# Merge phase: head-group sums of squares folded on the Vector engine, reduced in another PSUM bank, and moved behind the first output projection

A Trainium2 kernel in raw Bass, reviewed for correctness before it was run.

## The reference

~~~python
import jax
import jax.numpy as jnp
from jax import lax
import numpy as np
D_MODEL = 1024
BATCH = 1
SEQ = 512
DEPTH = 1
DEC_BATCH = 8
DEC_SEQ = 16
PAST_LEN = 512
CHUNK = 64
Q_BLOCK = 128
MIX_WIDTH = D_MODEL
SB_HEADS = 8
SB_HEAD_DIM = MIX_WIDTH // 2 // SB_HEADS
SB_WIDTH = SB_HEADS * SB_HEAD_DIM
MLA_HEADS = 8
MLA_NOPE_DIM = 64
MLA_ROPE_DIM = 32
MLA_V_DIM = (MIX_WIDTH - SB_WIDTH) // MLA_HEADS
MLA_WIDTH = MLA_HEADS * MLA_V_DIM
MLA_Q_RANK = 384
MLA_KV_RANK = 256
MLA_QK_DIM = MLA_NOPE_DIM + MLA_ROPE_DIM
MLA_SCALE = MLA_QK_DIM ** -0.5
ROPE_BASE = 10000.0
IN_SPLITS = (SB_WIDTH, 2 * SB_WIDTH, 3 * SB_WIDTH,
             3 * SB_WIDTH + MLA_Q_RANK, 3 * SB_WIDTH + MLA_Q_RANK + MLA_KV_RANK)
IN_WIDTH = 3 * SB_WIDTH + MLA_Q_RANK + MLA_KV_RANK + MLA_ROPE_DIM
PEER_HEADS = 8
PEER_N_KEYS = 128
PEER_N_EXPERTS = PEER_N_KEYS * PEER_N_KEYS
PEER_KEY_DIM = 256
PEER_HALF = PEER_KEY_DIM // 2
PEER_TOPK = 16
PEER_TOKEN_BLOCK = 256
ADA_SCALE = 0.5
NORM_EPS = 1e-6
kernel_name = 'sb_mla_peer_streaming_encoder_step'
def rmsnorm(x, g):
    xf = x.astype(jnp.float32)
    y = xf * lax.rsqrt(jnp.mean(xf * xf, axis=-1, keepdims=True) + NORM_EPS)
    return (y * g.astype(jnp.float32)).astype(x.dtype)
def rope(x, pos):
    half = x.shape[-1] // 2
    inv = ROPE_BASE ** (-jnp.arange(half, dtype=jnp.float32) / half)
    ang = pos.astype(jnp.float32)[:, None] * inv[None, :]
    shape = (1, pos.shape[0]) + (1,) * (x.ndim - 3) + (half,)
    cos = jnp.cos(ang).reshape(shape)
    sin = jnp.sin(ang).reshape(shape)
    x1 = x[..., :half].astype(jnp.float32)
    x2 = x[..., half:].astype(jnp.float32)
    return jnp.concatenate([x1 * cos - x2 * sin, x2 * cos + x1 * sin], axis=-1).astype(x.dtype)
def stick_breaking_block(q, k, v, q_pos, k_pos):
    z = jnp.einsum('bqhd,bkhd->bhqk', q, k).astype(jnp.float32) * (SB_HEAD_DIM ** -0.5)
    valid = k_pos[None, :] < q_pos[:, None]
    log_keep = jnp.where(valid, jax.nn.log_sigmoid(-z), 0.0)
    tail = lax.cumsum(log_keep, axis=3, reverse=True) - log_keep
    a = jnp.where(valid, jnp.exp(jax.nn.log_sigmoid(z) + tail), 0.0)
    return jnp.einsum('bhqk,bkhd->bqhd', a.astype(v.dtype), v)
def chunk_causal_softmax(s, q_pos, k_pos):
    visible = (k_pos[None, :] // CHUNK) <= (q_pos[:, None] // CHUNK)
    return jax.nn.softmax(jnp.where(visible, s.astype(jnp.float32) * MLA_SCALE, -jnp.inf), axis=-1)
def peer(h, w_peer_q, sub_keys_1, sub_keys_2, u_experts, v_experts):
    B, T, D = h.shape
    x = h.reshape(B * T, D)
    n = x.shape[0]
    q = (x @ w_peer_q).reshape(n, PEER_HEADS, 2, PEER_HALF)
    s1 = jnp.einsum('nhk,ek->nhe', q[:, :, 0], sub_keys_1).astype(jnp.float32)
    s2 = jnp.einsum('nhk,ek->nhe', q[:, :, 1], sub_keys_2).astype(jnp.float32)
    v1, i1 = lax.top_k(s1, PEER_TOPK)
    v2, i2 = lax.top_k(s2, PEER_TOPK)
    cand_s = (v1[..., :, None] + v2[..., None, :]).reshape(n, PEER_HEADS, PEER_TOPK * PEER_TOPK)
    cand_i = (i1[..., :, None] * PEER_N_KEYS + i2[..., None, :]).reshape(n, PEER_HEADS, PEER_TOPK * PEER_TOPK)
    top_s, top_j = lax.top_k(cand_s, PEER_TOPK)
    idx = jnp.take_along_axis(cand_i, top_j, axis=-1)
    gate = jax.nn.softmax(top_s, axis=-1)
    n_pad = (-n) % PEER_TOKEN_BLOCK
    nb = (n + n_pad) // PEER_TOKEN_BLOCK
    xb = jnp.pad(x, ((0, n_pad), (0, 0))).reshape(nb, PEER_TOKEN_BLOCK, D)
    ib = jnp.pad(idx, ((0, n_pad), (0, 0), (0, 0))).reshape(nb, PEER_TOKEN_BLOCK, PEER_HEADS, PEER_TOPK)
    gb = jnp.pad(gate, ((0, n_pad), (0, 0), (0, 0))).reshape(nb, PEER_TOKEN_BLOCK, PEER_HEADS, PEER_TOPK)
    def token_block(args):
        xt, it, gt = args
        u = u_experts[it]
        act = jax.nn.gelu(jnp.einsum('td,thkd->thk', xt, u).astype(jnp.float32), approximate=False) * gt
        return jnp.einsum('thk,thkd->td', act.astype(xt.dtype), v_experts[it])
    out = lax.map(token_block, (xb, ib, gb)).reshape(nb * PEER_TOKEN_BLOCK, D)[:n]
    return out.reshape(B, T, D)
def hybrid_layer(x, c, pos, past, w_ada, b_ada, g_mix_pre, g_mix_post, g_ffn_pre, g_ffn_post,
                 w_in, g_q_lat, g_kv_lat, w_uq, w_uk, w_uv, g_sb_out, g_mla_out, w_out,
                 w_peer_q, sub_keys_1, sub_keys_2, u_experts, v_experts):
    B, T, _ = x.shape
    ada = jax.nn.silu(c) @ w_ada + b_ada
    sh1, sc1, gt1, sh2, sc2, gt2 = jnp.split(ada[:, None, :], 6, axis=-1)
    h = rmsnorm(x, g_mix_pre) * (1 + sc1) + sh1
    sb_q, sb_k, sb_v, q_lat, ckv, krope = jnp.split(h @ w_in, IN_SPLITS, axis=-1)
    sb_q = sb_q.reshape(B, T, SB_HEADS, SB_HEAD_DIM)
    sb_k = sb_k.reshape(B, T, SB_HEADS, SB_HEAD_DIM)
    sb_v = sb_v.reshape(B, T, SB_HEADS, SB_HEAD_DIM)
    q = (rmsnorm(q_lat, g_q_lat) @ w_uq).reshape(B, T, MLA_HEADS, MLA_QK_DIM)
    q_nope = q[..., :MLA_NOPE_DIM]
    q_rope = rope(q[..., MLA_NOPE_DIM:], pos)
    ckv = rmsnorm(ckv, g_kv_lat)
    krope = rope(krope, pos)
    if past is None:
        k_nope = jnp.einsum('btc,chn->bthn', ckv, w_uk)
        v_mla = jnp.einsum('btc,chv->bthv', ckv, w_uv)
        sb_parts, mla_parts = [], []
        for i in range(T // Q_BLOCK):
            lo, hi = i * Q_BLOCK, (i + 1) * Q_BLOCK
            qp, kp = pos[lo:hi], pos[:hi]
            sb_parts.append(stick_breaking_block(sb_q[:, lo:hi], sb_k[:, :hi], sb_v[:, :hi], qp, kp))
            s = (jnp.einsum('bqhn,bkhn->bhqk', q_nope[:, lo:hi], k_nope[:, :hi])
                 + jnp.einsum('bqhr,bkr->bhqk', q_rope[:, lo:hi], krope[:, :hi]))
            p = chunk_causal_softmax(s, qp, kp)
            mla_parts.append(jnp.einsum('bhqk,bkhv->bqhv', p.astype(v_mla.dtype), v_mla[:, :hi]))
        sb_o = jnp.concatenate(sb_parts, axis=1)
        mla_o = jnp.concatenate(mla_parts, axis=1)
    else:
        c_sb_k, c_sb_v, c_ckv, c_krope = past
        kp = jnp.arange(c_sb_k.shape[1] + T)
        all_sb_k = jnp.concatenate([c_sb_k, sb_k], axis=1)
        all_sb_v = jnp.concatenate([c_sb_v, sb_v], axis=1)
        sb_o = stick_breaking_block(sb_q, all_sb_k, all_sb_v, pos, kp)
        all_ckv = jnp.concatenate([c_ckv, ckv], axis=1)
        all_kr = jnp.concatenate([c_krope, krope], axis=1)
        q_abs = jnp.einsum('bthn,chn->bthc', q_nope, w_uk)
        s = (jnp.einsum('bqhc,bkc->bhqk', q_abs, all_ckv)
             + jnp.einsum('bqhr,bkr->bhqk', q_rope, all_kr))
        p = chunk_causal_softmax(s, pos, kp)
        o_lat = jnp.einsum('bhqk,bkc->bqhc', p.astype(all_ckv.dtype), all_ckv)
        mla_o = jnp.einsum('bqhc,chv->bqhv', o_lat, w_uv)
    merged = jnp.concatenate([rmsnorm(sb_o.reshape(B, T, SB_WIDTH), g_sb_out),
                              rmsnorm(mla_o.reshape(B, T, MLA_WIDTH), g_mla_out)], axis=-1)
    x = x + gt1 * rmsnorm(merged @ w_out, g_mix_post)
    h2 = rmsnorm(x, g_ffn_pre) * (1 + sc2) + sh2
    f = peer(h2, w_peer_q, sub_keys_1, sub_keys_2, u_experts, v_experts)
    x = x + gt2 * rmsnorm(f, g_ffn_post)
    return x, (sb_k, sb_v, ckv, krope)
def setup_inputs(seed: int = 0) -> dict:
    key = jax.random.key(seed)
    ks = iter(jax.random.split(key, 40))
    f32 = jnp.float32
    def nrm(shape, scale):
        return jax.random.normal(next(ks), shape, f32) * scale
    def gain(shape):
        return 1.0 + 0.02 * jax.random.normal(next(ks), shape, f32)
    L, D = DEPTH, D_MODEL
    return {
        'x_prompt': nrm((BATCH, SEQ, D), 1.0),
        'x_sample': nrm((DEC_BATCH, DEC_SEQ, D), 1.0),
        'c_prompt': nrm((BATCH, D), 1.0),
        'c_sample': nrm((DEC_BATCH, D), 1.0),
        'cache_sb_k': nrm((L, DEC_BATCH, PAST_LEN, SB_HEADS, SB_HEAD_DIM), 1.0),
        'cache_sb_v': nrm((L, DEC_BATCH, PAST_LEN, SB_HEADS, SB_HEAD_DIM), 1.0),
        'cache_mla_ckv': nrm((L, DEC_BATCH, PAST_LEN, MLA_KV_RANK), 1.0),
        'cache_mla_krope': nrm((L, DEC_BATCH, PAST_LEN, MLA_ROPE_DIM), 1.0),
        'w_ada': nrm((L, D, 6 * D), ADA_SCALE * D ** -0.5),
        'b_ada': nrm((L, 6 * D), 0.01),
        'g_mix_pre': gain((L, D)),
        'g_mix_post': gain((L, D)),
        'g_ffn_pre': gain((L, D)),
        'g_ffn_post': gain((L, D)),
        'w_in': nrm((L, D, IN_WIDTH), D ** -0.5),
        'g_q_lat': gain((L, MLA_Q_RANK)),
        'g_kv_lat': gain((L, MLA_KV_RANK)),
        'w_uq': nrm((L, MLA_Q_RANK, MLA_HEADS * MLA_QK_DIM), MLA_Q_RANK ** -0.5),
        'w_uk': nrm((L, MLA_KV_RANK, MLA_HEADS, MLA_NOPE_DIM), MLA_KV_RANK ** -0.5),
        'w_uv': nrm((L, MLA_KV_RANK, MLA_HEADS, MLA_V_DIM), MLA_KV_RANK ** -0.5),
        'g_sb_out': gain((L, SB_WIDTH)),
        'g_mla_out': gain((L, MLA_WIDTH)),
        'w_out': nrm((L, MIX_WIDTH, D), MIX_WIDTH ** -0.5),
        'w_peer_q': nrm((L, D, PEER_HEADS * PEER_KEY_DIM), D ** -0.5),
        'sub_keys_1': nrm((L, PEER_N_KEYS, PEER_HALF), PEER_HALF ** -0.5),
        'sub_keys_2': nrm((L, PEER_N_KEYS, PEER_HALF), PEER_HALF ** -0.5),
        'u_experts': nrm((L, PEER_N_EXPERTS, D), D ** -0.5),
        'v_experts': nrm((L, PEER_N_EXPERTS, D), 1.0),
    }
def reference(x_prompt, x_sample, c_prompt, c_sample, cache_sb_k, cache_sb_v, cache_mla_ckv,
              cache_mla_krope, w_ada, b_ada, g_mix_pre, g_mix_post, g_ffn_pre, g_ffn_post,
              w_in, g_q_lat, g_kv_lat, w_uq, w_uk, w_uv, g_sb_out, g_mla_out, w_out,
              w_peer_q, sub_keys_1, sub_keys_2, u_experts, v_experts):
    pos_p = jnp.arange(x_prompt.shape[1])
    pos_s = cache_sb_k.shape[2] + jnp.arange(x_sample.shape[1])
    y_p, y_s = x_prompt, x_sample
    sbk_p, sbv_p, ckv_p, kr_p = [], [], [], []
    sbk_s, sbv_s, ckv_s, kr_s = [], [], [], []
    for l in range(DEPTH):
        lw = (w_ada[l], b_ada[l], g_mix_pre[l], g_mix_post[l], g_ffn_pre[l], g_ffn_post[l],
              w_in[l], g_q_lat[l], g_kv_lat[l], w_uq[l], w_uk[l], w_uv[l], g_sb_out[l],
              g_mla_out[l], w_out[l], w_peer_q[l], sub_keys_1[l], sub_keys_2[l],
              u_experts[l], v_experts[l])
        y_p, (a, b, cc, d) = hybrid_layer(y_p, c_prompt, pos_p, None, *lw)
        sbk_p.append(a); sbv_p.append(b); ckv_p.append(cc); kr_p.append(d)
        past = (cache_sb_k[l], cache_sb_v[l], cache_mla_ckv[l], cache_mla_krope[l])
        y_s, (a, b, cc, d) = hybrid_layer(y_s, c_sample, pos_s, past, *lw)
        sbk_s.append(a); sbv_s.append(b); ckv_s.append(cc); kr_s.append(d)
    return (y_p, y_s,
            jnp.stack(sbk_p), jnp.stack(sbv_p), jnp.stack(ckv_p), jnp.stack(kr_p),
            jnp.stack(sbk_s), jnp.stack(sbv_s), jnp.stack(ckv_s), jnp.stack(kr_s))
_drawn_inputs = setup_inputs
def setup_inputs(seed=0):
    import zlib
    import numpy as np
    out = dict(_drawn_inputs(seed))
    spreads = {}
    factors = {'g_ffn_post': 8.0, 'g_q_lat': 2.751}
    for name, (base, spread) in spreads.items():
        noise = np.random.default_rng([zlib.crc32(name.encode()), seed]).standard_normal(out[name].shape)
        drawn = base * np.exp(spread * noise) if base else spread * noise
        out[name] = jnp.asarray(drawn.astype(out[name].dtype))
    for name, factor in factors.items():
        out[name] = (out[name] * factor).astype(out[name].dtype)
    return out
~~~

## The kernel before

This version passed the check below.

Parts that the change does not touch are left out, as marked.

~~~python
import math
from contextlib import ExitStack
import numpy as np
import concourse.bass as bass
from concourse import mybir
F32 = mybir.dt.float32
U32 = mybir.dt.uint32
BF16 = mybir.dt.bfloat16
F32R = mybir.dt.float32r
ALU = mybir.AluOpType
ACT = mybir.ActivationFunctionType
AX_X = mybir.AxisListType.X
P = 128
D = 1024
KD = D // P
SEQ = 512
NSEQ = 8
STEP = 16
PAST = 512
KEYS = PAST + STEP
N = SEQ + NSEQ * STEP
NT = N // P
PT = SEQ // P
HALF = N // 2
GT = 2
DT = NT - GT
DN = DT * P
CHUNK = 64
H = 8
HD = 64
SBW = H * HD
QR = 384
KVR = 256
ROPE = 32
RH = ROPE // 2
QK = HD + ROPE
LAT = QR + KVR + ROPE
INW = 3 * SBW + LAT
NKEYS = 128
TOPK = 16
NEXP = NKEYS * NKEYS
NQ = 2 * H
EPS = 1e-6
NEG = -1e30
MLA_SCALE = float(QK) ** -0.5
SB_SCALE = float(HD) ** -0.5
NC_ = 1 + NSEQ
WIDE = 96
COPIES = WIDE // NC_ + 1
HI, LO = 0, 1
PASSES = ((HI, HI), (HI, LO), (LO, HI))
NM = 6 * KD
SH1, SC1, GT1, SH2, SC2, GT2 = (KD * i for i in range(6))
VECTORS = [("b_ada", NM), ("g_mix_pre", KD), ("g_mix_post", KD), ("g_ffn_pre", KD), ("g_ffn_post", KD),
# ... lines 55 to 59 left out
NV = _at
CONSTS = [("ident", P), ("iota", P), ("keep", P), ("drop", P), ("ones", 8), ("cos", NT * RH), ("sin", NT * RH),
# ... lines 62 to 66 left out
NCONST = _at
def constant_table():
# ... lines 69 to 78 left out
    pos = np.concatenate([np.arange(SEQ), PAST + np.tile(np.arange(STEP), NSEQ)]).astype(np.float32)
# ... lines 80 to 99 left out
def build(nc, A):
    ctx = ExitStack()
    KB = 1024
    BASE = 16512
    def sb(name, kb, shape, dt=F32):
        return nc.alloc_sbuf_tensor_at(name, shape, dt, offset=BASE + int(kb * KB))
    def run(phase):
        mine = {}
        def sem(name):
            if name not in mine:
                mine[name] = nc.alloc_semaphore(name)
# ... lines 111 to 114 left out
    with ctx:
        PS = ctx.enter_context(nc.psum_tensor("PS", [P, 8, 512], F32))
        const = sb("const", 0, [P, NCONST])
        C = {k: const[:, a:a + n] for k, (a, n) in CCOL.items()}
        ident = C["ident"]
        KC = NCONST * 4 / KB
# ... lines 121 to 133 left out
def phase_condition_and_project(nc, A, env):
    sb, sem, PS, ident = (env[k] for k in ("sb", "sem", "PS", "ident"))
    const, vecT, adaT, coef, stat, cT, x, hT = (env[k] for k in ("const", "vecT", "adaT", "coef", "stat", "cT", "x", "hT"))
    GROUPS = [(SBW, SBW), (2 * SBW, SBW), (3 * SBW, LAT // 2), (3 * SBW + LAT // 2, LAT // 2), (0, SBW)]
    NG = len(GROUPS)
    hin = [sb("hin_hi", 66, [P, KD, N], F32R), sb("hin_lo", 46, [P, KD, N], F32R)]
    raw = sb("win_raw", 86, [P, KD * SBW])
    WA = 2
    NWA = 2 * KD // WA
    SLOTS_A = NWA // 2
# ... lines 144 to 174 left out
    sbv_dram = ([A["sbv_p"][0, 0, t * P:(t + 1) * P].rearrange("t h d -> t (h d)") for t in range(PT)]
                + [A["sbv_s"][0].rearrange("b q h d -> (b q) (h d)")])
    def half(g, i):
        n = KD * GROUPS[g][1]
        return slice(i * n // 2, (i + 1) * n // 2) if g == 0 else slice(0, n)
    def columns(buf, g):
        return buf[:, 0:KD * GROUPS[g][1]].rearrange("p (k m) -> p k m", k=KD)
    with nc.Block() as block:
# ... lines 183 to 219 left out
        def _(act):
# ... lines 221 to 253 left out
            def upper_columns(g, i=0):
# ... lines 255 to 257 left out
                elif g == 1:
                    act.wait_ge(ada_psum, NWA)
                act.activation(win[g % 2][HI][:, half(g, i)], raw[:, half(g, i)], ACT.Copy).then_inc(w_hi, 1)
            normed(0)
            normed(1)
# ... lines 263 to 366 left out
        def _(dve):
# ... lines 368 to 377 left out
            dve.wait_ge(x_sq, NT)
            dve.tensor_scalar(stat[:, 1, 0:NT], stat[:, 0, 0:NT], 1.0 / D, EPS, ALU.mult, ALU.add).then_inc(x_rstd, 1)
            dve.wait_ge(x_sqrt, 1)
            dve.reciprocal(stat[:, 2, 0:NT], stat[:, 1, 0:NT]).then_inc(x_rstd, 1)
# ... lines 382 to 440 left out
def phase_latents(nc, A, env):
    sb, sem, PS, C, ident = (env[k] for k in ("sb", "sem", "PS", "C", "ident"))
    vecT, stat, lat, junk, qT = (env[k] for k in ("vecT", "stat", "lat", "junk", "qT"))
    CQ, CK = QR // P, KVR // P
# ... lines 445 to 476 left out
    NITEM = H + PT + 2 * H * CK // 4
# ... lines 478 to 487 left out
    with nc.Block() as block:
# ... lines 489 to 616 left out
        def _(dve):
            step = Step(dve, l_step)
            dve.wait_ge(l_sq, 2 * NT)
            dve.tensor_scalar(stat[:, 3, 0:NT], stat[:, 3, 0:NT], 1.0 / QR, EPS, ALU.mult, ALU.add).then_inc(l_var, 1)
            dve.tensor_scalar(stat[:, 4, 0:NT], stat[:, 4, 0:NT], 1.0 / KVR, EPS, ALU.mult, ALU.add).then_inc(l_var, 1)
            a, b = lat[:, :, nrope:nrope + RH], lat[:, :, nrope + RH:LAT]
            u, v = (rtmp[:, i, 0:NT * RH].rearrange("p (t r) -> p t r", r=RH) for i in range(2))
# ... lines 624 to 669 left out
def phase_prompt_attention(nc, A, env):
    sb, sem, PS, C, ident = (env[k] for k in ("sb", "sem", "PS", "C", "ident"))
    stat, qz, kT, vt, qmT, kmT, vm = (env[k] for k in ("stat", "qz", "kT", "vt", "qmT", "kmT", "vm"))
    osT = sb("osT", 135, [P, SBW // P, N])
    omT = sb("omT", 145, [P, SBW // P, N])
    env["env"].update(osT=osT, omT=omT)
    t1 = sb("t1", 189, [P, 2, SEQ])
# ... lines 677 to 683 left out
    NREST = NM - 2 * KD
# ... lines 685 to 688 left out
    S = {n: sem("pa_" + n) for n in names}
    ROUNDS = [(i, hp) for i in range(PT) for hp in range(H // 2)]
    R = len(ROUNDS)
# ... lines 692 to 694 left out
    with nc.Block() as block:
# ... lines 696 to 747 left out
        def _(pe):
            def sb_scores(r):
# ... lines 750 to 752 left out
                for j in range(2):
                    pe.matmul(PS[:, j, 0:W(r)], qz[j][:, hp, i * P:(i + 1) * P], kT[:, hp, 0:W(r)], start=True, stop=False)
                    mm = pe.matmul(PS[:, j, i * P:(i + 1) * P], ident, C["drop"], start=False, stop=True)
                mm.then_inc(S["z_psum"], 1)
            def mla_scores(r):
# ... lines 758 to 760 left out
                for j in range(2):
                    h = 2 * hp + j
                    pe.matmul(PS[:, 2 + j, 0:W(r)], qmT[:, h, i * P:(i + 1) * P], kmT[:, h, 0:W(r)], start=True, stop=False)
                    mm = pe.matmul(PS[:, 2 + j, i * P:(i + 1) * P], C["chunk_row"][0:QK, :], C["chunk_col"][0:QK, :], start=False, stop=True)
                mm.then_inc(S["s_psum"], 1)
            def transposes(r, src, need, count, free, done):
# ... lines 767 to 809 left out
        def _(dve):
# ... lines 811 to 840 left out
            for r, (i, hp) in enumerate(ROUNDS):
# ... lines 842 to 846 left out
                for j in range(2):
                    rev = (lambda b: b[:, j, last::-1])
                    dve.tensor_tensor_scan(rev(t2), C["ones"][:, 0:1].broadcast_to((P, w)), rev(t1), 0.0, ALU.mult, ALU.add).then_inc(S["tail"], 1)
                dve.wait_ge(S["tail"], 2 * (r + 1))
                dve.tensor_tensor(t2[:, :, 0:w], PS[:, 0:2, 0:w], t2[:, :, 0:w], ALU.subtract).then_inc(S["logit"], 1)
# ... lines 852 to 867 left out
def phase_sample_attention(nc, A, env):
    sb, sem, PS, C, ident = (env[k] for k in ("sb", "sem", "PS", "C", "ident"))
    stat, qT, kT, qmT, ckvT, krT, qabsT, osT, omT = (env[k] for k in ("stat", "qT", "kT", "qmT", "ckvT", "krT", "qabsT", "osT", "omT"))
    KBLK, CQ, CK = PAST // P, SBW // P, KVR // P
    flat = PS[:].rearrange("p b n -> p (b n)")
    z, s = flat[:, 0:KEYS], flat[:, 1024:1024 + KEYS]
    s_new = flat[:, 1024 + PAST:1024 + PAST + WIDE]
    kc = [sb("kc0", 46, [P, KBLK, SBW]), sb("kc1", 99, [P, KBLK, SBW])]
    vc = [sb("vc0", 54, [P, KBLK, SBW]), sb("vc1", 107, [P, KBLK, SBW])]
    cc = [sb("cc0", 62, [P, KBLK, KVR]), sb("cc1", 115, [P, KBLK, KVR])]
    kr = [sb("kr0", 201, [P, KBLK, QK]), sb("kr1", 119, [P, KBLK, QK])]
    vnew = [sb("vnew0", 155, [P, SBW]), sb("vnew1", 131.5, [P, SBW])]
    cnew = [sb("cnew0", 157, [P, KVR]), sb("cnew1", 133.5, [P, KVR])]
    keyT = sb("keyT", 10, [P, CQ, PAST])
# ... lines 882 to 888 left out
    aT, pT = sb("saT", 196, [P, KBLK + 1, P]), sb("spT", 198.5, [P, KBLK + 1, P])
    wuv = sb("wuv_again", 203, [P, CK, SBW])
    peak, total, inverse = stat[:, 3, 0:1], stat[:, 4, 0:1], stat[:, 5, 0:1]
    names = ("zeroed qblk_ready q_ready z_psum s_psum z_abs soft1 soft2 soft tail logit a_ready s_peak s_bias "
             "p_exp p_inv p_ready turned turn0 turn1 ol_psum ol_out os_psum os_out om_psum om_out wuv_in").split()
    S = {n: sem("sa_" + n) for n in names}
    IN = {n: [sem(f"sa_{n}{i}") for i in range(2)] for n in ("kc_in", "vc_in", "cc_in", "kr_in", "new_in")}
    turn = [S["turn0"], S["turn1"]]
    KV, OWN = CQ + CK + 1, 4
    PER = OWN + KV
    def new_cols(b, step=STEP):
        return bass.ds(SEQ + b * step, step)
    def wide(cols):
        return cols.unsqueeze(1).broadcast_to((cols.shape[0], WIDE // STEP, STEP))
    def loop(eng, body):
        with eng.Fori(0, NSEQ // 2 - 1) as pair:
            body(pair, 0, True, True)
            body(pair, 1, True, True)
        body(NSEQ // 2 - 1, 0, True, False)
        body(NSEQ // 2 - 1, 1, False, False)
    def place(e, n, caches):
# ... lines 910 to 938 left out
    with nc.Block() as block:
# ... lines 940 to 1018 left out
        def _(pe):
# ... lines 1020 to 1024 left out
            def cache_pieces(e, count, ns, bank_of, before):
                for n in ns:
                    bank = bank_of(n)
                    if n < CQ:
                        src, arrived, rows, width = kc[e], "kc_in", P, slice(n * P, (n + 1) * P)
                    elif n < CQ + CK:
                        src, arrived, rows, width = cc[e], "cc_in", P, slice((n - CQ) * P, (n - CQ + 1) * P)
                    else:
                        src, arrived, rows, width = kr[e], "kr_in", QK, slice(0, QK)
                    pe.wait_ge(IN[arrived][e], count)
                    turn_piece([PS[0:rows, 4 + bank, k * P:(k + 1) * P] for k in range(KBLK)],
# ... lines 1036 to 1039 left out
            def scores(b):
# ... lines 1041 to 1043 left out
                for c in range(CQ):
                    pe.matmul(flat[:, PAST:PAST + WIDE], qblk[:, c, :], wide(kT[:, c, new_cols(b)]), start=c == 0, stop=False)
                mm = pe.matmul(flat[:, PAST:PAST + WIDE], ident, wide(C["new_drop"]), start=False, stop=True)
                mm.then_inc(S["z_psum"], 1)
                pe.wait_ge(S["q_ready"], (b + 1) * 2)
                for c in range(CK):
                    pe.matmul(s[:, 0:PAST], qabs[:, c, :], latT[:, c, :], start=c == 0, stop=False)
                pe.matmul(s[:, 0:PAST], qrot[:], rotT[:], start=False, stop=True)
                for c in range(CK):
                    pe.matmul(s_new, qabs[:, c, :], wide(ckvT[:, c, new_cols(b)]), start=c == 0, stop=False)
                pe.matmul(s_new, qrot[:], wide(krT[:, bass.ds(b * STEP, STEP)]), start=False, stop=True).then_inc(S["s_psum"], 1)
            scores(0)
            cache_pieces(1, 16, range(KV), lambda n: (KV + n) % 2, lambda n: (KV + n) // 2 + 1)
            def body(pair, e, more, caches):
                b = pair * 2 + e
                for w, (src, need) in enumerate(((pr, "p_ready"), (t2, "a_ready"))):
                    if w and more:
                        pe.wait_ge(S["logit"], b + 1)
                        scores(b + 1)
# ... lines 1063 to 1078 left out
                    else:
                        pe.wait_ge(IN["vc_in"][e], pair * 16 + 16)
                        pe.wait_ge(S["os_out"], b + 1)
                        for c in range(CQ):
# ... lines 1083 to 1085 left out
                            if c == CQ - 1:
                                mm.then_inc(S["os_psum"], 1)
                            if caches and c:
                                cache_pieces(e, pair * 16 + 32, ((), (0, 1), (2, 3), (4, 5, 6))[c],
                                             lambda n: parity(e, OWN + n, caches), lambda n: before(pair, e, OWN + n, caches))
# ... lines 1091 to 1093 left out
            for h in range(H):
                rows = slice((h % 2) * HD, (h % 2 + 1) * HD)
                for c in range(CK):
                    mm = pe.matmul(PS[rows, 4, h // 2 * P:(h // 2 + 1) * P], wuv[:, c, h * HD:(h + 1) * HD], olatT[:, c, h, :],
# ... lines 1098 to 1100 left out
        def _(dve):
            def copy(dst, src):
                return dve.tensor_copy(dst, src)
            def queries(b):
                for j in range(2):
                    rows = slice(j * HD, (j + 1) * HD)
                    diag = qblk[rows].rearrange("p c (h q) -> p (c h) q", q=STEP)[:, j::H + 2, :]
                    ins = dve.tensor_copy(diag, qT[rows, :, new_cols(b)])
# ... lines 1109 to 1117 left out
            def weights(b, weights_turned):
# ... lines 1119 to 1129 left out
                if weights_turned is not None:
                    dve.wait_ge(S["turned"], weights_turned)
                dve.tensor_tensor_scan(t2[:, ::-1], C["ones"][:, 0:1].broadcast_to((P, KEYS)), t1[:, ::-1], 0.0, ALU.mult, ALU.add).then_inc(S["tail"], 1)
                dve.wait_ge(S["tail"], b + 1)
                dve.tensor_tensor(t2[:], z, t2[:], ALU.subtract).then_inc(S["logit"], 1)
            weights(0, None)
            evacuate_first(dve, copy, 1, 1)
            queries(1)
            def body(pair, e, more, caches):
                b = pair * 2 + e
                evacuate(dve, copy, 1, pair, e, range(OWN), caches)
                if more:
                    weights(b + 1, pair * (2 * PER) + (2 * KV + (PER if caches else OWN) * e + OWN))
                if caches:
                    evacuate(dve, copy, 1, pair, e, range(OWN, PER), caches)
                    queries(b + 2)
                dve.wait_ge(S["os_psum"], b + 1)
                for j in range(2):
                    rows = slice(j * HD, (j + 1) * HD)
                    own = PS[rows, 6, :].rearrange("p (c q) -> p c q", q=STEP)[:, j::H + 2, :]
                    ins = dve.tensor_copy(osT[rows, :, new_cols(b)], own)
                ins.then_inc(S["os_out"], 1)
            loop(dve, body)
            dve.wait_ge(S["om_psum"], 1)
            dve.tensor_copy(omT[:, :, SEQ:N], PS[:, 4, :].rearrange("p (c n) -> p c n", c=CQ)).then_inc(S["om_out"], 1)
def phase_merge(nc, A, env):
    sb, sem, PS, C, ident = (env[k] for k in ("sb", "sem", "PS", "C", "ident"))
    vecT, adaT, coef, stat, x, hT, osT, omT = (env[k] for k in ("vecT", "adaT", "coef", "stat", "x", "hT", "osT", "omT"))
    CW = SBW // P
    wout = sb("wout", 155, [P, KD, D])
    wq = [sb(f"wq{k}", 66 + 8 * k, [P, NQ * P]) for k in range(KD)]
    y = [sb(f"y{i}", 187 + 4 * i, [P, D]) for i in range(2)]
    gated = sb("gated", 130, [P, 2, KD, NC_])
    skey_raw = sb("skey_raw", 133, [P, 2, P])
    per_query = sb("per_query", 46, [P, 2, KD, P])
    xn = [sb(f"xm{i}", 195 + 4 * i, [P, D]) for i in range(2)]
    sq = sb("sq", 187, [P, 2 * CW, N])
    junk = sb("mjunk", 203, [P, D])[:]
    gmix, gffn = sb("gmix", 10, [P, 2, D]), sb("gffn", 18, [P, 2, D])
    env["env"].update(gffn=gffn, wq=wq, skey_raw=skey_raw)
    names = ("squared scaled ss_psum g_var g_sqrt g_rstd oa_psum ob_psum ya_ready y_ready y_sq y_var y_sqrt y_rstd "
             "gated row_psum row_ready mixed x1_ready x_sq x_var x_sqrt x_rstd xn_ready xT_psum h_ready step").split()
    S = {n: sem("mg_" + n) for n in names}
    wout_in = [sem(f"mg_wout_in{k}") for k in range(2)]
    wq_in = nc.alloc_semaphore("wq_in")
    sk_in, q_psum = nc.alloc_semaphore("sub_keys_in"), nc.alloc_semaphore("peer_q_psum")
    env["env"].update(wq_in=wq_in, sk_in=sk_in, q_psum=q_psum)
    x_in = [sem(f"mg_x_in{t}") for t in range(NT)]
    x_dram = [A["x_prompt"][0, t * P:(t + 1) * P, :] for t in range(PT)] + [A["x_sample"].rearrange("b q d -> (b q) d")]
    groups = ((osT, "g_sb_out"), (omT, "g_mla_out"))
    with nc.Block() as block:
        @block.sync
        def _(sp):
            for k in range(2):
                sp.dma_start(wout[:, 4 * k:4 * k + 4, :], A["w_out"][0, 4 * k * P:4 * (k + 1) * P].rearrange("(k p) m -> p k m", p=P)
                             ).then_inc(wout_in[k], 16)
            for t in range(NT):
                sp.dma_start(x[:, t, :], x_dram[t]).then_inc(x_in[t], 16)
            for i in range(2):
                sp.dma_start(skey_raw[:, i, :], A[f"sub_keys_{i + 1}"][0]).then_inc(sk_in, 16)
            for k in range(KD):
                sp.dma_start(wq[k][:], A["w_peer_q"][0, k * P:(k + 1) * P, :]).then_inc(wq_in, 16)
        @block.gpsimd
        def _(pool):
            pass
        @block.scalar
        def _(act):
            for g, (o, _) in enumerate(groups):
                act.activation(sq[:, g * CW:(g + 1) * CW, :], o[:], ACT.Square).then_inc(S["squared"], 1)
            for i in range(4):
                act.wait_ge(S["row_psum"], i + 1)
                act.activation((gmix, gffn)[i // 2][:, i % 2, :].rearrange("p (b n) -> p b n", b=2),
                               PS[:, 4:6, :] if i % 2 else PS[:, 6:8, :], ACT.Copy).then_inc(S["row_ready"], 1)
            act.wait_ge(S["g_var"], 1)
            act.activation(stat[:, 0, 0:2 * NT], stat[:, 0, 0:2 * NT], ACT.Sqrt).then_inc(S["g_sqrt"], 1)
            act.wait_ge(S["g_rstd"], 1)
            def attention_half(t):
                act.wait_ge(S["oa_psum"], t + 1)
                act.activation(y[t % 2][:].rearrange("p (b n) -> p b n", b=2), PS[:, 0:2, :], ACT.Copy,
                               scale=stat[:, 1, 2 * t:2 * t + 1]).then_inc(S["ya_ready"], 1)
            def mean_square(src, row, t, ready, count, squared, var, sqrt):
                act.wait_ge(S[ready], t + 1)
                if count:
                    act.wait_ge(S[count[0]], count[1])
                act.activation(junk, src, ACT.Square, accum_out=stat[:, row, t:t + 1]).then_inc(S[squared], 1)
                act.wait_ge(S[var], t + 1)
                act.activation(stat[:, row, t:t + 1], stat[:, row, t:t + 1], ACT.Sqrt).then_inc(S[sqrt], 1)
            attention_half(0)
            for t in range(NT):
                mean_square(y[t % 2][:], 2, t, "y_ready", ("x_sq", t) if t else ("ss_psum", 1), "y_sq", "y_var", "y_sqrt")
                mean_square(x[:, t, :], 4, t, "x1_ready", ("y_sq", t + 1), "x_sq", "x_var", "x_sqrt")
                act.wait_ge(S["x_rstd"], t + 1)
                if t >= 2:
                    act.wait_ge(S["xT_psum"], 2 * (t - 1))
                act.activation(xn[t % 2][:], x[:, t, :], ACT.Copy, scale=stat[:, 5, t:t + 1]).then_inc(S["xn_ready"], 1)
                if t + 1 < NT:
                    attention_half(t + 1)
        @block.tensor
        def _(pe):
            pe.wait_ge(S["gated"], 4)
            for i in range(4):
                if i >= 2:
                    pe.wait_ge(S["row_ready"], i - 1)
                for k in range(KD):
                    per_token = gated[:, i // 2, k, 0:1].broadcast_to((P, P)) if i % 2 == 0 else per_query[:, i // 2, k, :]
                    bank = (6 if i % 2 == 0 else 4) + k // 4
                    mm = pe.matmul(PS[:, bank, (k % 4) * P:(k % 4 + 1) * P], per_token, ident, start=True, stop=True)
                mm.then_inc(S["row_psum"], 1)
            pe.wait_ge(S["squared"], 2)
            for t in range(NT):
                for g in range(2):
                    for c in range(CW):
                        mm = pe.matmul(PS[:, 0, 2 * t + g:2 * t + g + WIDE], sq[:, g * CW + c, t * P:(t + 1) * P],
                                       C["ones"][:, 0:1].broadcast_to((P, WIDE)),
                                       start=c == 0, stop=c == CW - 1)
            mm.then_inc(S["ss_psum"], 1)
            def project(t):
                for g, (o, _) in enumerate(groups):
                    if t == 0:
                        pe.wait_ge(wout_in[g], 16)
                        pe.wait_ge(S["scaled"], CW * (g + 1))
                        if g == 0:
                            pe.wait_ge(S["g_var"], 1)
                    else:
                        pe.wait_ge(S[("ya_ready", "y_ready")[g]], t)
                    for b in range(2):
                        for c in range(CW):
                            mm = pe.matmul(PS[:, 2 * g + b, :], o[:, c, t * P:(t + 1) * P], wout[:, g * CW + c, b * 512:(b + 1) * 512],
                                           start=c == 0, stop=c == CW - 1)
                    mm.then_inc(S[("oa_psum", "ob_psum")[g]], 1)
            def turn(t):
                pe.wait_ge(S["xn_ready"], t + 1)
                if t == 0:
                    pe.wait_ge(S["row_ready"], 4)
                for b in range(2):
                    if t >= 2:
                        pe.wait_ge(S["h_ready"], 2 * (t - 2) + b + 1)
                    for j in range(4):
                        k = 4 * b + j
                        mm = pe.transpose(PS[:, 4 + 2 * (t % 2) + b, j * P:(j + 1) * P], xn[t % 2][:, k * P:(k + 1) * P], ident)
                    mm.then_inc(S["xT_psum"], 1)
            def first_queries(g):
                pe.wait_ge(wq_in, 16 * KD)
                pe.wait_ge(S["ya_ready"], NT)
                pe.wait_ge(S["h_ready"], 2)
                for j in range(4):
                    m = 4 * g + j
                    for k in range(KD):
                        mm = pe.matmul(PS[:, g, j * P:(j + 1) * P], wq[k][:, m * P:(m + 1) * P], hT[:, k, 0:P], start=k == 0, stop=k == KD - 1)
                mm.then_inc(q_psum, 1)
            for t in range(NT):
                project(t)
                if t:
                    turn(t - 1)
            first_queries(0)
            turn(NT - 1)
            first_queries(1)
        @block.vector
        def _(dve):
            step = Step(dve, S["step"])
            for i, (row, name) in enumerate(((GT1, "g_mix_post"), (GT2, "g_ffn_post"))):
                gain = vecT[:, VROW[name]:VROW[name] + KD].unsqueeze(2).broadcast_to((P, KD, NC_))
                dve.tensor_tensor(gated[:, i], adaT[:, row:row + KD, :], gain, ALU.mult).then_inc(S["gated"], 1)
            dve.wait_ge(S["gated"], 2)
            for i in range(2):
                dve.tensor_copy(per_query[:, i].rearrange("p k (s q) -> p k s q", q=STEP),
                                gated[:, i, :, 1:NC_].unsqueeze(3).broadcast_to((P, KD, NSEQ, STEP))).then_inc(S["gated"], 1)
            dve.wait_ge(S["squared"], 2)
            for o, name in groups:
                for c in range(CW):
                    g = vecT[:, VROW[name] + c:VROW[name] + c + 1]
                    dve.tensor_scalar(o[:, c, :], o[:, c, :], g, None, ALU.mult).then_inc(S["scaled"], 1)
            dve.wait_ge(S["ss_psum"], 1)
            dve.tensor_scalar(stat[:, 0, 0:2 * NT], PS[:, 0, 0:2 * NT], 1.0 / SBW, EPS, ALU.mult, ALU.add).then_inc(S["g_var"], 1)
            dve.wait_ge(S["g_sqrt"], 1)
            dve.reciprocal(stat[:, 1, 0:2 * NT], stat[:, 0, 0:2 * NT]).then_inc(S["g_rstd"], 1)
            dve.wait_ge(S["g_rstd"], 1)
            def factor(row, t, squared, var, sqrt, done):
                dve.wait_ge(S[squared], t + 1)
                dve.tensor_scalar(stat[:, row, t:t + 1], stat[:, row, t:t + 1], 1.0 / D, EPS, ALU.mult, ALU.add).then_inc(S[var], 1)
                dve.wait_ge(S[sqrt], t + 1)
                dve.reciprocal(stat[:, row + 1, t:t + 1], stat[:, row, t:t + 1]).then_inc(S[done], 1)
            def shifted(t):
                for b in range(2):
                    dve.wait_ge(S["xT_psum"], 2 * t + b + 1)
                    modulate(dve, step, hT, PS[:, 4 + 2 * (t % 2) + b, :], coef[:, 1], adaT[:, SH2:SH2 + KD, :], t, b, S["h_ready"])
            for t in range(NT):
                dve.wait_ge(S["ob_psum"], t + 1)
                dve.wait_ge(S["ya_ready"], t + 1)
                v = y[t % 2][:].rearrange("p (b n) -> p b n", b=2)
                dve.scalar_tensor_tensor(out=v, in0=PS[:, 2:4, :], scalar=stat[:, 1, 2 * t + 1:2 * t + 2], in1=v,
                                         op0=ALU.mult, op1=ALU.add).then_inc(S["y_ready"], 1)
                factor(2, t, "y_sq", "y_var", "y_sqrt", "y_rstd")
                dve.wait_ge(S["y_rstd"], t + 1)
                dve.wait_ge(S["row_ready"], 2)
                dve.scalar_tensor_tensor(out=y[t % 2][:], in0=y[t % 2][:], scalar=stat[:, 3, t:t + 1], in1=gmix[:, int(t >= PT), :],
                                         op0=ALU.mult, op1=ALU.mult).then_inc(S["mixed"], 1)
                dve.wait_ge(S["mixed"], t + 1)
                dve.wait_ge(x_in[t], 16)
                dve.tensor_tensor(x[:, t, :], x[:, t, :], y[t % 2][:], ALU.add).then_inc(S["x1_ready"], 1)
                factor(4, t, "x_sq", "x_var", "x_sqrt", "x_rstd")
                if t:
                    shifted(t - 1)
            shifted(NT - 1)
def phase_keys(nc, A, env):
    sb, sem, PS, C, ident = (env[k] for k in ("sb", "sem", "PS", "C", "ident"))
    hT = env["hT"]
    wq = env["wq"]
    qp = [sb(f"qp{i}", 130 + 8 * i, [P, NQ, P]) for i in range(2)]
    sc = [sb(f"sc{i}", 162 + 8 * i, [P, NQ, NKEYS]) for i in range(2)]
    SHORT = TOPK // 2
    NCAND = TOPK + (SHORT - 1) * SHORT + SHORT
    cand = sb("cand", 178, [P, H, NCAND])
# ... lines 1343 to 1363 left out
    S = {n: sem("pk_" + n) for n in names}
    S["q_psum"] = env["q_psum"]
    skey_raw = env["skey_raw"]
    with nc.Block() as block:
# ... lines 1368 to 1371 left out
        def _(pool):
# ... lines 1373 to 1376 left out
            for t in range(NT - 1):
                pool.wait_ge(S["hot_ready"], t + 1)
                sync(pool.tensor_tensor(hot[:], hot[:], topf[t % 2][:].unsqueeze(3).broadcast_to((P, NQ, TOPK, TOPK)), ALU.mult))
                src = hot
                for half in halves:
                    w = half.shape[2]
                    ins = pool.tensor_tensor(half[:], src[:, :, 0:w, :], src[:, :, w:2 * w, :], ALU.add)
                    if src is hot:
                        ins.then_inc(S["hot_used"], 1)
                        pool.wait_ge(S["hot_used"], t + 1)
                    else:
                        sync(ins)
                    src = half
                pairs = src[:].rearrange("p (h i) m k -> p h i m k", i=2)
                for i in range(2):
# ... lines 1392 to 1396 left out
        def _(act):
# ... lines 1398 to 1405 left out
            for t in range(NT):
                queries(t, 0)
                for g in range(4):
                    if g < 3:
                        queries(t, g + 1)
                    if t >= 2 and g == 0:
                        act.wait_ge(S["topped"], t - 1)
                    act.wait_ge(S["s_psum"], 4 * t + g + 1)
# ... lines 1414 to 1426 left out
        def _(pe):
# ... lines 1428 to 1443 left out
            for t in range(NT):
                queries(t, 0)
                for g in range(4):
# ... lines 1447 to 1453 left out
                    for j in range(4):
                        m = 4 * g + j
                        mm = pe.matmul(PS[:, 2 + g, j * P:(j + 1) * P], qp[t % 2][:, m, :], skey[:, m % 2, :], start=True, stop=True)
                    mm.then_inc(S["s_psum"], 1)
            pe.wait_ge(S["q_ready"], NT * (NQ // 4))
# ... lines 1459 to 1473 left out
        def _(dve):
# ... lines 1475 to 1536 left out
            src = hot
            for half in halves:
                w = half.shape[2]
                sync(dve.tensor_tensor(half[:], src[:, :, 0:w, :], src[:, :, w:2 * w, :], ALU.add))
                src = half
            pairs = src[:].rearrange("p (h i) m k -> p h i m k", i=2)
            for i in range(2):
# ... lines 1544 to 1560 left out
TB = 64
PARTS = 4
SLOTS = GT * H * TOPK
LAG = 2 * TOPK
AHEAD = 3
# ... lines 1566 to 1578 left out
def phase_gates(nc, A, env):
# ... lines 1580 to 1582 left out
    G = 4
# ... lines 1584 to 1590 left out
    v_in = [nc.alloc_semaphore(f"v_in{i}") for i in range(2)]
    row_in = [nc.alloc_semaphore(f"row_in{i}") for i in range(len(rows))]
    parts = [nc.alloc_semaphore(f"gates_part{i}") for i in range(PARTS)]
# ... lines 1594 to 1597 left out
    S = {n: sem("gt_" + n) for n in "marked hot_ready weighed hot_used table_ready".split()}
    stored = [nc.alloc_semaphore(f"gates_stored{i}") for i in range(2)]
    env["env"].update(gates_stored=stored)
    BLOCKS, INNER = DN // TB, TB // (G * G)
    PB = INNER * G
    def loop(eng, body, edge=None):
        def groups(pair, e, i, last):
            for g in range(G):
                body(pair * (2 * PB) + i * G + (e * PB + g), g, e, i * (G * G) + g * G, pair * (2 * TB) + i * (G * G) + (e * TB + g * G),
                     last and g == G - 1)
        def block_of_tokens(pair, e, last):
            if edge:
# ... lines 1610 to 1612 left out
            if last:
                groups(pair, e, INNER - 1, True)
        with eng.Fori(0, BLOCKS // 2 - 1) as pair:
            for e in range(2):
# ... lines 1617 to 1619 left out
    with nc.Block() as block:
        @block.sync
        def _(sp):
# ... lines 1623 to 1631 left out
            for i in range(PARTS):
                keys = slice(i * NKEYS // PARTS, (i + 1) * NKEYS // PARTS)
                sp.dma_start(A["gates"][BLOCKS - 1, :, keys, :], stage[1][:, keys, :]).then_inc(parts[i], 16)
            sp.wait_ge(u_in, 16 * len(u))
# ... lines 1636 to 1657 left out
        def _(pe):
            pe.sem_inc(S["hot_used"], G)
            def body(n, g, e, at, token, last):
# ... lines 1661 to 1663 left out
                for j in range(G):
                    mm = pe.matmul(PS[:, g, j * NKEYS:(j + 1) * NKEYS], second[g][:, j, :], first[g][:, j, :], start=True, stop=True)
                mm.then_inc(S["hot_used"], 1)
            loop(pe, body)
# ... lines 1668 to 1687 left out
def phase_experts(nc, A, env):
# ... lines 1689 to 1691 left out
    NCH = NEXP // P
    QUAD = 4
    NQUAD = NCH // QUAD
    BLK = DN // TB
    UR = len(u)
# ... lines 1697 to 1703 left out
    R = len(rows)
    LATE = 5
    dots = sb("dots", 16.5, [P, GT, H * TOPK])
    y = [vacc[:, t, :] for t in range(GT)] + [sb(f"yo{i}", 106 + 4 * i, [P, D])[:] for i in range(DT)]
    junk = htok[:, 0, :]
    names = ("uT_psum uT_hi uT_lo s_psum gelu weighed a_hi a_lo v_hi v_lo f_psum f_sq f_var f_sqrt f_rstd scaled "
             "y_ready dotted dot_gelu weight summed").split()
    S = {n: sem("ex_" + n) for n in names}
    u_in = [sem(f"ex_u_in{i}") for i in range(UR)]
# ... lines 1713 to 1715 left out
    PER = len(steps) // NCH
# ... lines 1717 to 1723 left out
    def quads(eng, body):
        body(0, True, False)
        with eng.Fori(1, NQUAD - 1) as i:
            body(i, False, False)
        body(NQUAD - 1, False, True)
    with nc.Block() as block:
        @block.sync
        def _(sp):
            def body(i, first, last):
                for q in range(QUAD):
                    if not first:
                        sp.wait_ge(S["uT_psum"], i * (2 * QUAD) + 2 * (q + 1 - UR))
                        sp.dma_start(u[q][:], A["u_experts"][0, bass.ds(i * (QUAD * P) + q * P, P), :]).then_inc(u_in[q], 16)
                    if first and q == 0:
                        sp.wait_ge(env["gates_stored"][0], 16 * (BLK // 2 + 1))
                        sp.wait_ge(env["gates_stored"][1], 16 * (BLK // 2))
                        sp.wait_ge(env["gates_parts"][0], 16)
                        sp.dma_start(gt[0][:], A["gates"][0:BLK, :, 0:QUAD, :].rearrange("b p c n -> p b c n")).then_inc(g_in[0], 16)
                    if first and q < 2:
                        continue
                    sp.wait_ge(S["v_lo"], i * QUAD + q - 1)
                    sp.dma_start(vraw[q % 2][:], A["v_experts"][0, bass.ds(i * (QUAD * P) + q * P, P), :]).then_inc(v_in[q % 2], 16)
            def gates(i, e, first):
# ... lines 1747 to 1751 left out
                sp.dma_start(gt[e][:], A["gates"][0:BLK, :, bass.ds(i * QUAD + QUAD, QUAD), :].rearrange("b p c n -> p b c n")
                             ).then_inc(g_in[e], 16)
            body(0, True, False)
            gates(0, 1, True)
            with sp.Fori(0, NQUAD // 2 - 1) as j:
                for e in range(2):
                    body(j * 2 + (e + 1), False, False)
                    gates(j * 2 + (e + 1), e, False)
            body(NQUAD - 1, False, True)
            for t in range(NT):
                sp.wait_ge(S["y_ready"], t + 1)
                sp.dma_start(y_dram[t], y[t]).then_inc(y_out, 16)
            sp.wait_ge(y_out, 16 * NT)
# ... lines 1765 to 1786 left out
        def _(act):
# ... lines 1788 to 1791 left out
            def activated(g):
# ... lines 1793 to 1795 left out
                act.activation(cols, cols, ACT.Gelu).then_inc(S["dot_gelu"], 1)
            def squared(t):
                if t < GT:
                    act.wait_ge(S["summed"], (t + 1) * H * TOPK)
# ... lines 1800 to 1811 left out
            for q in range(NCH):
                if q == first_done:
                    squared(0)
                if q == first_done + 1:
                    rooted(0)
# ... lines 1817 to 1883 left out
        def _(dve):
# ... lines 1885 to 1910 left out
            def variance(t):
                dve.wait_ge(S["f_sq"], t + 1)
                dve.tensor_scalar(stat[:, 0, t:t + 1], stat[:, 0, t:t + 1], 1.0 / D, EPS, ALU.mult, ALU.add).then_inc(S["f_var"], 1)
            def finish(t):
                dve.wait_ge(S["f_sqrt"], t + 1)
                dve.reciprocal(stat[:, 1, t:t + 1], stat[:, 0, t:t + 1]).then_inc(S["f_rstd"], 1)
                dve.wait_ge(S["f_rstd"], t + 1)
                dve.scalar_tensor_tensor(out=y[t].rearrange("p (b n) -> p b n", b=2), in0=result(t), scalar=stat[:, 1, t:t + 1],
                                         in1=gffn[:, int(t >= PT), :].rearrange("p (b n) -> p b n", b=2),
                                         op0=ALU.mult, op1=ALU.mult).then_inc(S["scaled"], 1)
                dve.wait_ge(S["scaled"], t + 1)
                dve.tensor_tensor(y[t], y[t], x[:, t, :], ALU.add).then_inc(S["y_ready"], 1)
            turned(0, 0)
            turned(0, 1)
# ... lines 1925 to 1944 left out
_INS = ["x_prompt", "x_sample", "c_prompt", "c_sample", "cache_sb_k", "cache_sb_v", "cache_mla_ckv", "cache_mla_krope",
        "w_ada", "b_ada", "g_mix_pre", "g_mix_post", "g_ffn_pre", "g_ffn_post", "w_in", "g_q_lat", "g_kv_lat", "w_uq",
        "w_uk", "w_uv", "g_sb_out", "g_mla_out", "w_out", "w_peer_q", "sub_keys_1", "sub_keys_2", "u_experts", "v_experts"]
_OUTS = [("y_p", (1, SEQ, D)), ("y_s", (NSEQ, STEP, D)),
# ... lines 1949 to 1951 left out
def declare(nc, arrays):
    dram = {}
    for name in _INS + ["table"]:
        a = arrays[name]
        dram[name] = nc.dram_tensor(f"in_{name}", a.shape, mybir.dt.from_np(a.dtype), kind="ExternalInput").ap()
    for name, shape in _OUTS:
        dram[name] = nc.dram_tensor(f"out_{name}", shape, F32, kind="ExternalOutput").ap()
    dram["gates"] = nc.dram_tensor("gates", (N // TB, NKEYS, NKEYS, TB), F32).ap()
# ... lines 1960 to 1971 left out
~~~

## The change

The merge phase needs, for every token, the sum of squares of the two attention outputs. The change adds the four squared chunks of each group together on the Vector engine, so TensorE needs one ones-matmul per token tile and group instead of four accumulating ones. The sums go to PSUM bank 6 instead of bank 0, so the first projection no longer waits for `g_var`. They are issued between the two halves of `project(0)`, where they overlap with useful matmuls.

~~~diff
--- before.py
+++ after.py
@@ -1166,9 +1166,9 @@
     sq = sb("sq", 187, [P, 2 * CW, N])
     junk = sb("mjunk", 203, [P, D])[:]
     gmix, gffn = sb("gmix", 10, [P, 2, D]), sb("gffn", 18, [P, 2, D])
     env["env"].update(gffn=gffn, wq=wq, skey_raw=skey_raw)
-    names = ("squared scaled ss_psum g_var g_sqrt g_rstd oa_psum ob_psum ya_ready y_ready y_sq y_var y_sqrt y_rstd "
+    names = ("squared folded scaled ss_psum g_var g_sqrt g_rstd oa_psum ob_psum ya_ready y_ready y_sq y_var y_sqrt y_rstd "
              "gated row_psum row_ready mixed x1_ready x_sq x_var x_sqrt x_rstd xn_ready xT_psum h_ready step").split()
     S = {n: sem("mg_" + n) for n in names}
     wout_in = [sem(f"mg_wout_in{k}") for k in range(2)]
     wq_in = nc.alloc_semaphore("wq_in")
@@ -1234,30 +1234,30 @@
                     per_token = gated[:, i // 2, k, 0:1].broadcast_to((P, P)) if i % 2 == 0 else per_query[:, i // 2, k, :]
                     bank = (6 if i % 2 == 0 else 4) + k // 4
                     mm = pe.matmul(PS[:, bank, (k % 4) * P:(k % 4 + 1) * P], per_token, ident, start=True, stop=True)
                 mm.then_inc(S["row_psum"], 1)
-            pe.wait_ge(S["squared"], 2)
-            for t in range(NT):
-                for g in range(2):
-                    for c in range(CW):
-                        mm = pe.matmul(PS[:, 0, 2 * t + g:2 * t + g + WIDE], sq[:, g * CW + c, t * P:(t + 1) * P],
-                                       C["ones"][:, 0:1].broadcast_to((P, WIDE)),
-                                       start=c == 0, stop=c == CW - 1)
-            mm.then_inc(S["ss_psum"], 1)
+            def sums():
+                pe.wait_ge(S["folded"], 4)
+                pe.wait_ge(S["row_ready"], 1)
+                for t in range(NT):
+                    for g in range(2):
+                        mm = pe.matmul(PS[:, 6, 2 * t + g:2 * t + g + WIDE], sq[:, g * CW, t * P:(t + 1) * P],
+                                       C["ones"][:, 0:1].broadcast_to((P, WIDE)), start=True, stop=True)
+                mm.then_inc(S["ss_psum"], 1)
             def project(t):
                 for g, (o, _) in enumerate(groups):
                     if t == 0:
                         pe.wait_ge(wout_in[g], 16)
                         pe.wait_ge(S["scaled"], CW * (g + 1))
-                        if g == 0:
-                            pe.wait_ge(S["g_var"], 1)
                     else:
                         pe.wait_ge(S[("ya_ready", "y_ready")[g]], t)
                     for b in range(2):
                         for c in range(CW):
                             mm = pe.matmul(PS[:, 2 * g + b, :], o[:, c, t * P:(t + 1) * P], wout[:, g * CW + c, b * 512:(b + 1) * 512],
                                            start=c == 0, stop=c == CW - 1)
                     mm.then_inc(S[("oa_psum", "ob_psum")[g]], 1)
+                    if t == 0 and g == 0:
+                        sums()
             def turn(t):
                 pe.wait_ge(S["xn_ready"], t + 1)
                 if t == 0:
                     pe.wait_ge(S["row_ready"], 4)
@@ -1298,10 +1298,16 @@
             for o, name in groups:
                 for c in range(CW):
                     g = vecT[:, VROW[name] + c:VROW[name] + c + 1]
                     dve.tensor_scalar(o[:, c, :], o[:, c, :], g, None, ALU.mult).then_inc(S["scaled"], 1)
+            for g in range(2):
+                half = slice(g * CW, g * CW + 2)
+                dve.tensor_tensor(sq[:, half, :], sq[:, half, :], sq[:, g * CW + 2:g * CW + 4, :], ALU.add).then_inc(S["folded"], 1)
+            for g in range(2):
+                dve.wait_ge(S["folded"], g + 1)
+                dve.tensor_tensor(sq[:, g * CW, :], sq[:, g * CW, :], sq[:, g * CW + 1, :], ALU.add).then_inc(S["folded"], 1)
             dve.wait_ge(S["ss_psum"], 1)
-            dve.tensor_scalar(stat[:, 0, 0:2 * NT], PS[:, 0, 0:2 * NT], 1.0 / SBW, EPS, ALU.mult, ALU.add).then_inc(S["g_var"], 1)
+            dve.tensor_scalar(stat[:, 0, 0:2 * NT], PS[:, 6, 0:2 * NT], 1.0 / SBW, EPS, ALU.mult, ALU.add).then_inc(S["g_var"], 1)
             dve.wait_ge(S["g_sqrt"], 1)
             dve.reciprocal(stat[:, 1, 0:2 * NT], stat[:, 0, 0:2 * NT]).then_inc(S["g_rstd"], 1)
             dve.wait_ge(S["g_rstd"], 1)
             def factor(row, t, squared, var, sqrt, done):
~~~

## The check

The check is the build for the chip, then a run in the instruction-level simulator with its race detector on. The run must end, and the outputs must be finite and agree with the reference within bounds. The ways it can end:

A. it passes
B. a data race: two accesses to the same memory (SBUF, PSUM or DRAM) that nothing orders, a PSUM bank conflict among them
C. a semaphore race: a wait that different increments can meet, or an increment or clear that is not ordered with a wait and can change what the wait sees
D. deadlock or hang: instructions wait on each other for ever, whether the build finds the cycle, the simulator stops, or the run times out
E. NaN or inf turns up in an output or on the way
F. wrong values: finite, but they differ from the reference by more than the check allows
G. a read of memory that was never written or still holds another tile's data, or an access out of bounds
H. the build refuses the kernel: no space, an operand or instruction that the hardware rules do not allow, or a check of the builder such as low-precision accumulation
I. the chip stops the program with an error

## The review, before the run

Sizes: NT = 5, CW = 4, N = 640, WIDE = 96. `sums` issues 10 matmuls and touches bank 6, columns 0 to 104.

**Bank 6, the new home of the sums.** Its other users in this phase are the row broadcasts and `turn`.
- The row loop uses `bank = (6 if i % 2 == 0 else 4) + k // 4`, so rows i = 0 and i = 2 both fill banks 6 and 7.
- ScalarE drains them with `PS[:, 4:6, :] if i % 2 else PS[:, 6:8, :]` and increments `row_ready` once per row.
- The drain of row 0 is therefore `row_ready` 1, and the second drain of bank 6 (row 2, into `gffn[:, 0]`) is `row_ready` 3.

`sums()` holds `pe.wait_ge(S["row_ready"], 1)`. TensorE has already passed `row_ready` 1 before row 2 and 2 before row 3, through `pe.wait_ge(S["row_ready"], i - 1)`. The new wait therefore orders nothing. Nothing on `row_ready` makes the sums wait for ScalarE's read of row 2.

Other paths from that read to the sums:
- `wout_in[0]` comes from a DMA that waits for nothing.
- `scaled` and `folded` come from VectorE, whose only ScalarE dependency by then is `squared` ≥ 2. Those two squares stand before all four row copies in ScalarE's stream.
- VectorE's first `row_ready` wait is inside the token loop, after `ss_psum`.
- `turn(0)` waits for `row_ready` 4, but it comes later in TensorE's stream.

No edge exists. ScalarE's read of `PS[:, 6:8, :]` for i = 2 and TensorE's write of `PS[:, 6, 2 * t + g:...]` are unordered on the same bytes. If the sums came first, the leading columns of `gffn[:, 0]` would hold sums. The Trainium skill's PSUM page also treats two engines in one bank and quadrant as a collision. VectorE's `g_var` read of bank 6 is unordered with that copy as well. In practice eight 512-column fp32 matmuls lie between row 3 and the sums, so the copy has probably finished and the values would probably be right. A detector that follows semaphores should still report it. A wait for 3 would close it.

**Bank 6 afterwards.** `turn(1)` writes banks 6 and 7 after `xn_ready` 2, which follows from VectorE work issued after the `g_var` read. Safe.

**Banks 0 and 1.** The sums no longer use bank 0, so dropping the `g_var` wait before `project(0)` is sound. ScalarE reads them after `oa_psum`.

**`sq` (187 to 207 KB).** ScalarE writes it, and VectorE's folds follow `dve.wait_ge(S["squared"], 2)`. The first two folds make `folded` 1 and 2. The second level waits for 1 and 2 in program order, then makes 3 and 4. TensorE waits for 4 and reads chunks 0 and 4, exactly the folded ones.

**Aliases of `sq`.** `y`, `xn` and `mjunk` lie on the same bytes. `y` is first written after `g_rstd`, which follows `ss_psum`. The first use of `junk` waits for `ss_psum`. Safe.

**Deadlock.** `project(0)` needs `scaled` 4 and `sums` needs `folded` 4. VectorE issues both before `dve.wait_ge(S["ss_psum"], 1)`. ScalarE reaches its `g_var` wait only after the four copies, whose matmuls precede the projection. No cycle. `ss_psum` gets one increment, and every wait on it asks for 1.

**PSUM flags and layout.** Each sum is a single `start=True, stop=True` matmul. Later ones start one column further right, so column 2t+g keeps its own value. VectorE reads columns 0 to 9, all written. Bank 6 has no accumulation group open.

**Numerics.** Adding four squares in fp32 before a 128-term reduction is only a reordering of the old sum. The elementwise in-place adds have matching [P, 2, 640] and [P, 640] shapes, and both inputs start at partition 0.

The place that deserves the least trust is the `row_ready` count in `sums()`.

Chances: A 0.08, B 0.86, C 0.02, D 0.01, E 0.005, F 0.01, G 0.005, H 0.005, I 0.005.

Forecast: B

## The result

The version failed with a data race.

~~~text
PsumBankConflict: PSUM bank conflict (core 0): PE WRITE(PS) and the earlier Activation READ(PS) both use PSUM bank 6, partitions 0-31, and nothing orders them: the earlier instruction is Activation instruction #335 and engine PE is only synchronized with Activation instructions through #334. Two engines may not access one 2048-byte PSUM bank within the same 32-partition quadrant at the same time, reads included and whether or not their bytes overlap (here partitions 0-127 on Activation and 0-127 on PE): the bank is one single-ported RAM per partition and the hardware does not arbitrate. On trn2 the NEFF runs to completion and NRT reports TRAINIUM_NC_ERROR_TYPE_PSUM_COLLISION (NRT_EXEC_COMPLETED_WITH_ERR, code 1004), a colliding read can return corrupted data and a colliding Activation or DVE write is mostly dropped; measured for every pairing of a PE write, an Activation read or write and a DVE read or write in one block, clean across quadrants and across banks. Order the two with a semaphore wait, or put them on different banks. (neuron-cc's scheduler fences such pairs, in a pass concourse does not run; Tile serializes the accesses to each PSUM bank.)
Prior Instruction I-4916 : ACT Activation wait:S[mg_row_psum]>=3 out=[dt.float32@gffn_4884_set:[[2048, 128], [1, 1024]]] in=[dt.float32@PS_set+3072:[[4096, 128], [1, 1024]], 0, 1, 0] func=ActivationFunctionType.Copy  update:S[mg_row_ready]++1
Current Instruction I-5044 :  PE Matmult wait:S[mg_row_ready]>=1 out=[dt.float32@PS_set+3072:[[4096, 128], [1, 96]]] in=[dt.float32@const_49_set+512:[[984, 128], [0, 96]], dt.float32@sq_4881_set:[[5120, 128], [1, 128]]] start_tensor_calc=True stop_tensor_calc=True tile_size=(128, 128) tile_position=(0, 0) 
~~~

## The repair

A later version passed the same check. Against the failing version:

~~~diff
--- before.py
+++ after.py
@@ -1231,19 +1231,19 @@
                 if i >= 2:
                     pe.wait_ge(S["row_ready"], i - 1)
                 for k in range(KD):
                     per_token = gated[:, i // 2, k, 0:1].broadcast_to((P, P)) if i % 2 == 0 else per_query[:, i // 2, k, :]
                     bank = (6 if i % 2 == 0 else 4) + k // 4
                     mm = pe.matmul(PS[:, bank, (k % 4) * P:(k % 4 + 1) * P], per_token, ident, start=True, stop=True)
                 mm.then_inc(S["row_psum"], 1)
             def sums():
                 pe.wait_ge(S["folded"], 4)
-                pe.wait_ge(S["row_ready"], 1)
+                pe.wait_ge(S["row_ready"], 3)
                 for t in range(NT):
                     for g in range(2):
                         mm = pe.matmul(PS[:, 6, 2 * t + g:2 * t + g + WIDE], sq[:, g * CW, t * P:(t + 1) * P],
                                        C["ones"][:, 0:1].broadcast_to((P, WIDE)), start=True, stop=True)
                 mm.then_inc(S["ss_psum"], 1)
             def project(t):
                 for g, (o, _) in enumerate(groups):
                     if t == 0:
                         pe.wait_ge(wout_in[g], 16)
~~~

## Why

**The fault.** The change moves the sums of squares into bank 6, which the row broadcasts of the same phase also use. The wait in front of them counts one row copy, but bank 6 is drained twice.

**Who uses bank 6.**
- TensorE fills four rows with `bank = (6 if i % 2 == 0 else 4) + k // 4`. Rows i = 0 and i = 2 go to banks 6 and 7, rows i = 1 and i = 3 to banks 4 and 5.
- ScalarE drains each row with `PS[:, 4:6, :] if i % 2 else PS[:, 6:8, :]` and increments `row_ready` once per copy. All four copies run in order on one engine, so `row_ready` reaches 1 after row 0, 2 after row 1, 3 after row 2 and 4 after row 3.
- The last read of bank 6 by ScalarE is therefore covered by `row_ready` 3.

**What TensorE knew at the sums.** In the row loop, `pe.wait_ge(S["row_ready"], i - 1)` has already waited for 1 before row 2 and for 2 before row 3. The new `pe.wait_ge(S["row_ready"], 1)` in `sums()` adds nothing to that. `folded`, `scaled` and `wout_in` do not help: VectorE's only wait on ScalarE by then is `squared`, which ScalarE raises before its row copies, and the load of `wout` waits for nothing. The wait for `row_ready` 4 in `turn(0)` comes later in TensorE's stream.

**How the message follows.**
- The earlier instruction, Activation #335, waits for `mg_row_psum` ≥ 3, writes `gffn` and reads `PS` from offset 3072 for 1024 elements. Since 3072 = 6 × 512, it reads banks 6 and 7. With a wait of i + 1 = 3 it is the copy of row i = 2.
- The later instruction writes 96 elements at the same offset 3072, takes `sq` at its start, and waits for `mg_row_ready` ≥ 1. Column 0 and `sq` offset 0 make it the first matmul of `sums()`, t = 0 and g = 0.
- TensorE is "only synchronized with Activation instructions through #334". That agrees with `row_ready` 2, the copy of row 1, which is the largest count TensorE has waited for. The copy of row 2 is the next one.

In the passing version the sums went to bank 0, which no row uses, so they needed no wait on `row_ready`. Besides those sums, banks 0 to 3 served the projections, and banks 0 and 1 later also `first_queries`.

**The repair.** Only one line changes: `pe.wait_ge(S["row_ready"], 3)` replaces the wait for 1. It puts the copy of row 2 before the first sum, so it cures the fault and does not merely quiet the check. It also orders VectorE's read `PS[:, 6, 0:2 * NT]` behind that copy, because VectorE waits for `ss_psum`, which now comes after `row_ready` 3. A wait for 4 is not needed, since row 3 is read from banks 4 and 5.

The wait cannot block for ever. ScalarE's third copy needs only `row_psum` 3, and TensorE raises that before it enters `project(0)`. The repaired version passed, so the folds, the removed `g_var` wait and the move behind the first projection half stand unchanged under this check.

**Not settled.** The message reports one conflict as a missing order, so it does not show whether the copy had already finished when the sums began. Between row 2 and the sums, TensorE issues the eight matmuls of row 3 and eight of 512 columns from `project(0)`. In the failing version VectorE's read was also unordered with the copy, but no message reports that.

## On a chip

Yes, if the copy and the sums meet in time: the Trainium skill's PSUM page says that two engines in one bank and quadrant raise a collision error, the run ends with status 1004, and a colliding read mostly returns wrong data, here in `gffn`. Sums that landed before the copy had read those columns would also put wrong values into `gffn[:, 0]`. Whether they overlap on a chip was not run; the matmuls between row 2 and the sums make it unlikely from the code's order alone.

## The review in hindsight

The forecast was right, and so was the place. The deciding step was to map each `row_ready` count to the bank that its copy reads, which gave "the second drain of bank 6 (row 2, into `gffn[:, 0]`) is `row_ready` 3". It then compared this with the counts TensorE had already waited for: "The new wait therefore orders nothing."

It did not stop at the one semaphore. It followed `wout_in`, `scaled`, `folded` and the later wait in `turn(0)` before saying "No edge exists." That closed the indirect orders that could have saved the code.

It also separated likely timing from order, with "the copy has probably finished", and still expected a report. Its one-number cure, "A wait for 3 would close it", is the repair that passed. The run shows no flaw in the rest.

## What to carry to other kernels

When scratch results move to another PSUM bank, list every earlier user of that bank in the phase and find the count that its last read produces. A wait on a semaphore shared by copies that run in order and alternate between banks needs at least the count of the last copy from this bank that precedes the new write, not the first. A wait that the same engine has already passed with an equal or higher value, on a semaphore that was not cleared or lowered in between, orders nothing new. Intervening work that makes the overlap unlikely does not replace a wait.
